# A change to a kernel

A Trainium2 kernel in raw Bass. Each change is traced through the code before it is run; then its result is given, and at the end why.

## The inputs

From the reference program:

~~~python
D_MODEL = 1024
BATCH = 1
SEQ = 1024
DEPTH = 1
ATTN_HEADS = 8
KV_HEADS = 2
HEAD_DIM = 64
ATTN_WIDTH = ATTN_HEADS * HEAD_DIM
KV_WIDTH = KV_HEADS * HEAD_DIM
CONV_CHANNELS = D_MODEL - ATTN_WIDTH
MIX_WIDTH = ATTN_WIDTH + CONV_CHANNELS
IN_WIDTH = ATTN_WIDTH + 2 * KV_WIDTH + 2 * CONV_CHANNELS
CONV_KERNEL = 31
WINDOW = 128
BLOCK = 128
ROPE_THETA = 10000.0
PEER_HEADS = 8
N_KEYS = 128
N_EXPERTS = N_KEYS * N_KEYS
PEER_QDIM = 256
PEER_TOPK = 16
PEER_BLOCK = 128
EPS = 1e-6
NEG = -1e30
kernel_name = "hymba_conformer_swa_peer_block"
_drawn_inputs = setup_inputs
def setup_inputs(seed: int = 0) -> dict:
    key = jax.random.key(seed)
    ks = jax.random.split(key, 20)
    f32 = jnp.float32
    L = DEPTH
    def gain(k, n):
        return (1.0 + 0.02 * jax.random.normal(k, (L, n), f32))
    return {
        "x": jax.random.normal(ks[0], (BATCH, SEQ, D_MODEL), f32),
        "norm_mix_g": gain(ks[1], D_MODEL),
        "w_in": jax.random.normal(ks[2], (L, D_MODEL, IN_WIDTH), f32) * D_MODEL ** -0.5,
        "conv_w": jax.random.normal(ks[3], (L, CONV_KERNEL, CONV_CHANNELS), f32) * CONV_KERNEL ** -0.5,
        "conv_b": 0.02 * jax.random.normal(ks[4], (L, CONV_CHANNELS), f32),
        "conv_ln_g": gain(ks[5], CONV_CHANNELS),
        "conv_ln_b": 0.02 * jax.random.normal(ks[6], (L, CONV_CHANNELS), f32),
        "attn_sinks": 0.5 * jax.random.normal(ks[7], (L, ATTN_HEADS), f32),
        "attn_out_g": gain(ks[8], ATTN_WIDTH),
        "conv_out_g": gain(ks[9], CONV_CHANNELS),
        "w_out": jax.random.normal(ks[10], (L, MIX_WIDTH, D_MODEL), f32) * (0.5 * MIX_WIDTH ** -0.5),
        "norm_ffn_g": gain(ks[11], D_MODEL),
        "peer_w_q": jax.random.normal(ks[12], (L, D_MODEL, PEER_HEADS * PEER_QDIM), f32) * D_MODEL ** -0.5,
        "peer_sub_keys": jax.random.normal(ks[13], (L, PEER_HEADS, 2, N_KEYS, PEER_QDIM // 2), f32) * (PEER_QDIM // 2) ** -0.5,
        "peer_u": jax.random.normal(ks[14], (L, N_EXPERTS, D_MODEL), f32) * D_MODEL ** -0.5,
        "peer_v": jax.random.normal(ks[15], (L, N_EXPERTS, D_MODEL), f32) * 0.5,
        "final_norm_g": (1.0 + 0.02 * jax.random.normal(ks[16], (D_MODEL,), f32)),
    }
def setup_inputs(seed=0):
    import zlib
    import numpy as np
    out = dict(_drawn_inputs(seed))
    spreads = {}
    factors = {'conv_ln_b': 2.792,
     'attn_sinks': 8.0,
     'attn_out_g': 2.986,
     'conv_out_g': 2.864,
     'final_norm_g': 2.86}
    for name, (base, spread) in spreads.items():
        noise = np.random.default_rng([zlib.crc32(name.encode()), seed]).standard_normal(out[name].shape)
        drawn = base * np.exp(spread * noise) if base else spread * noise
        out[name] = __import__('jax').numpy.asarray(drawn.astype(out[name].dtype))
    for name, factor in factors.items():
        out[name] = (out[name] * factor).astype(out[name].dtype)
    return out
~~~

## The kernel

This version passes the check below. Parts that the changes do not touch are left out, as marked.

~~~python
from contextlib import ExitStack
import concourse.bass as bass
from concourse import mybir
P = 128
D = 1024
T = 1024
DK = D // P
NT = T // P
HEADS, KVH, HD = 8, 2, 64
GQ = HEADS // KVH
CONV = 512
CC = CONV // P
TAPS = 31
PH = 8
HP = 2 * PH
NKEY = 128
TOPK = 16
EPS = 1e-6
NEG = -1e30
LOWEST = -3.0e38
HALF = T // 2
HT = HALF // P
SUB = 32
HOT = 8
HQ = HOT // 4
BLOCKS = P // HOT
RAW = 4
ROWS = 2
ROWS_CREDIT = ROWS * HQ
BANKS = 2
WIDE = 4
NCAND = WIDE * TOPK + (TOPK - WIDE) * WIDE
UNITS = 2 * HP
ALONE = 20
SPREAD = 3
MIXED_TILES = 4
STEPS_PICK = 14
EARLY_STEPS = 7
LATE_STEPS = {0: 7, 1: 8, 2: 9, 3: 10, 4: 11, 6: 12, 8: 13}
INDEX_AFTER = (2, 4)
TURN_AFTER = 9
GC = 4
NG = NKEY // GC
CH_GATE, CH_K, CH_V, CH_Q = 0, 8, 9, 10
NCH = 14
C_ID, C_ONE, C_IOTA, C_ROT, C_MASK0, C_MASK, C_COS, C_SIN = 0, 128, 256, 384, 512, 768, 1024, 2048
C_END = 3072
G_MIX, G_FFN, G_ATT, G_CONV, B_CONV, LN_G, LN_B, SINK, CW = 0, 8, 16, 20, 24, 28, 32, 36, 44
G_EPS = CW + CC * TAPS
G_END = G_EPS + 1
F32 = mybir.dt.float32
F32R = mybir.dt.float32r
U32 = mybir.dt.uint32
BF16 = mybir.dt.bfloat16
ALU = mybir.AluOpType
ACT = mybir.ActivationFunctionType
AX = mybir.AxisListType
def decoder_block(nc, x, xT, w_in, w_out, w_q, keysT, uT, v_tab, consts, params, final_g, out):
    gates = nc.dram_tensor("gates", (2, NG, P, HALF // SUB, GC, SUB), F32, kind="Internal").ap()
# ... lines 60 to 62 left out
    def sb(name, shape, dt=F32, where=ctx):
        return where.enter_context(nc.sbuf_tensor(name, shape, dt))
    def sem(name):
        return ctx.enter_context(nc.semaphore(name))
    with ctx:
        acc = sb("acc", [P, NT, D])
        hnT = sb("hnT", [P, DK, T])
        con = sb("con", [P, C_COS])
        par = sb("par", [P, G_END])
# ... lines 72 to 76 left out
        wide = sb("wide", [P, DK, T], where=early)
        wbuf = sb("wbuf", [P, 4, DK, P], where=early)
        ubuf = sb("ubuf", [P, CC, T + TAPS - 1], where=early)
# ... lines 80 to 84 left out
        vv = sb("vv", [P, NT + 1, P], where=early)
        sm = sb("sm", [P, 3, GQ, 2 * P], where=early)
        pT = sb("pT", [P, 2 * GQ, P], where=early)
        att = sb("att", [P, 4, 6, GQ], where=early)
        tap = sb("tap", [P, 2, T], where=early)
        early.close()
        o_all = ubuf[:, :, :].rearrange("p c t -> p (c t)")[:, 0:NT * 512].rearrange("p (n d) -> p n d", n=NT)
        mid = ExitStack()
        s16 = sb("s16", [P, NT, HP, TOPK], where=mid)
        i16 = sb("i16", [P, NT, HP, TOPK], U32, where=mid)
        i16f = i16[:, :, :, :].bitcast(F32)
        wqbuf = sb("wqbuf", [P, 4, DK, P], where=mid)
        keys = sb("keys", [P, HP, NKEY], where=mid)
# ... lines 98 to 135 left out
        ps = ctx.enter_context(nc.psum_tensor("ps", [P, 8, 512], F32))
        sq4 = [P, PH, TOPK, TOPK]
        c4 = cand[:, :, :].rearrange("p h (a b) -> p h a b", a=TOPK)
        c4b = cand2[:, :, :].rearrange("p h (a b) -> p h a b", a=TOPK)
        def bank2(b):
            return ps[:, b:b + 2, :].rearrange("p b n -> p (b n)")
        consts_in, rope_in, params_in = sem("consts_in"), sem("rope_in"), sem("params_in")
        xT_in = [sem(f"xT_in{k}") for k in range(DK)]
        x_in = sem("x_in")
        w_in_slot = [sem(f"w_in_slot{k}") for k in range(4)]
        wq_in_slot = [sem(f"wq_in_slot{k}") for k in range(4)]
        wout_in, keys_in = sem("wout_in"), sem("keys_in")
        def sems(names):
            return [sem(n) for n in names.split()]
        pads_ready, sq_ready, sq_used, rms_root, hn_ready = sems("pads_ready sq_ready sq_used rms_root hn_ready")
        proj_ready = sem("proj_ready")
        pair_free = [sem("pair_free0"), sem("pair_free1")]
        raw_ready, rot_ready, rope_done, v_copied = sems("raw_ready rot_ready rope_done v_copied")
        gate_out, conv_dve, conv_pool = sems("gate_out conv_dve conv_pool")
        ln_sum, ln_stat, ln_y, ln_sq, ln_used = sems("ln_sum ln_stat ln_y ln_sq ln_used")
        sc_ready, sm_ready, sc_free, p_ready, pt_ready, pt_copied, o_ready, o_done = sems(
            "sc_ready sm_ready sc_free p_ready pt_ready pt_copied o_ready o_done")
        ao_root, ao_rec, ao_scaled, ao_t, ao_mixed = sems("ao_root ao_rec ao_scaled ao_t ao_mixed")
        wo_ready, h_ready, h_root, h_rec, h_scaled, h_t, hnT_ready = sems(
            "wo_ready h_ready h_root h_rec h_scaled h_t hnT_ready")
# ... lines 161 to 171 left out
        op_ready, op_free = sems("op_ready op_free")
        f_root, f_ready, fg_in = sems("f_root f_ready fg_in")
        f_out = [sem("f_out0"), sem("f_out1")]
        block = ctx.enter_context(nc.Block())
        STEPS = [(n, g) for n in range(NT) for g in range(KVH)]
        NS = len(STEPS)
        PAIR = [0, 2] * (NCH // 2)
        @block.sync
        def _(sp):
            sp.dma_start(con[:, :], consts[:, 0:C_COS]).then_inc(consts_in, 16)
            sp.dma_start(par[:, :], params).then_inc(params_in, 16)
            for k in range(DK):
                sp.dma_start(wide[:, k, :], xT[:, k, :]).then_inc(xT_in[k], 16)
            for c in range(4):
                sp.dma_start(wbuf[:, c, :, :], w_in[c]).then_inc(w_in_slot[c], 16)
            sp.dma_start(rope[:, :, :], consts[:, C_COS:C_END].rearrange("p (s t) -> p s t", s=2)).then_inc(rope_in, 16)
            for c in range(4, NCH):
                sp.wait_ge(proj_ready, c - 3)
                sp.dma_start(wbuf[:, c % 4, :, :], w_in[c]).then_inc(w_in_slot[c % 4], 16)
            sp.dma_start(acc[:, :, :], x.rearrange("(n p) d -> p n d", p=P)).then_inc(x_in, 16)
            sp.wait_ge(proj_ready, NCH)
            sp.dma_start(wide[:, :, :], w_out).then_inc(wout_in, 16)
            sp.wait_ge(wo_ready, NT)
            sp.dma_start(keys[:, :, :], keysT).then_inc(keys_in, 16)
            def load_wq(m):
                if m >= 4:
                    sp.wait_ge(q_ready, m - 3)
                sp.dma_start(wqbuf[:, m % 4, :, :], w_q[m % HP]).then_inc(wq_in_slot[m % 4], 16)
            def write_gates(half, m, s):
                sp.wait_ge(gp_free, (half * (HALF // SUB) + m + 1) * (SUB // 4) + BANKS)
                sp.dma_start(gates[half, :, :, m, :, :].rearrange("g p c t -> p g (c t)") if isinstance(m, int) else
                             gates[half, :, :, bass.ds(m, 1), :, :].rearrange("g p o c t -> p g (o c t)"),
                             gbuf[:, s, :, :].rearrange("p (g c) t -> p g (c t)", c=GC)).then_inc(gates_out[s], 16)
# ... lines 205 to 217 left out
            def load_gates(half, g):
                sp.dma_start(gt[:, :, :, :], gates[half, g]).then_inc(g_in, 16)
# ... lines 220 to 247 left out
        @block.gpsimd
        def _(pool):
            nc.gpsimd.memset(ubuf[:, :, 0:TAPS - 1], 0.0)
            nc.gpsimd.memset(kT[:, 0:P], 0.0)
            nc.gpsimd.memset(vv[:, 0, :], 0.0).then_inc(pads_ready, 1)
            pool.wait_ge(pads_ready, 1)
            for c in (0, CC - 1):
                u, y = ubuf[:, c, TAPS - 1:], hnT[:, 4 + c, :]
                pool.wait_ge(gate_out, 2 * c + 2)
                nc.gpsimd.tensor_tensor(u, u, y, ALU.mult)
                pool.drain()
                nc.gpsimd.tensor_scalar(y, ubuf[:, c, 0:T], par[:, CW + c * TAPS:CW + c * TAPS + 1],
                                        par[:, B_CONV + c:B_CONV + c + 1], ALU.mult, ALU.add)
                for k in range(1, TAPS):
                    nc.gpsimd.tensor_scalar(tap[:, k % 2, :], ubuf[:, c, k:k + T],
                                            par[:, CW + c * TAPS + k:CW + c * TAPS + k + 1], 0.0, ALU.mult, ALU.add)
                    pool.drain()
                    nc.gpsimd.tensor_tensor(y, y, tap[:, k % 2, :], ALU.add)
                pool.drain()
                pool.sem_inc(conv_pool, 1)
            pool.sem_inc(hot_scaled, RAW)
            def index(i, d):
                it = i16f[:, bass.ds(i, 1) if not isinstance(i, int) else slice(i, i + 1), :, :].rearrange("p o (h s) k -> p (o h) s k", s=2)
                cc = (c4, c4b)[d]
                pool.wait_ge(dig_ready, i * 2 + d + 1)
                nc.gpsimd.tensor_tensor(cc, cc, it[:, :, d, :].unsqueeze(2).to_broadcast(sq4), ALU.mult).then_inc(idx_ready, 1)
            def tile(i, u, ahead=2):
                for b in range(BLOCKS):
                    n = i * BLOCKS + b
                    pool.wait_ge(hot_eq, n + 1)
                    pool.wait_ge(gp_ready, (n + 1) * HQ)
                    gate = selG[:, u, b * HOT:(b + 1) * HOT].rearrange("p (c e) -> p c e", e=2)
                    nc.gpsimd.tensor_tensor(hot[:, b % ROWS, 1, :, :].rearrange("p (c e) k -> p c e k", e=2),
                                            marks[:, b % RAW, 1, :, :, :].rearrange("p c k e -> p c e k"),
                                            gate.unsqueeze(3).to_broadcast([P, HOT // 2, 2, NKEY]),
                                            ALU.mult).then_inc(hot_scaled, 1)
                    if ahead and b in INDEX_AFTER:
                        index(i + 1, INDEX_AFTER.index(b))
            for d in range(2):
                index(0, d)
            with pool.Fori(0, NT // 2 - 1) as j:
                for u in range(2):
                    tile(j * 2 + u, u)
            tile(NT - 2, 0, ahead=1)
            tile(NT - 1, 1, ahead=0)
        @block.scalar
        def _(act):
            for k in range(DK):
                act.wait_ge(xT_in[k], 16)
                if k >= 2:
                    act.wait_ge(sq_used, k - 1)
                nc.scalar.activation(tmp[:, k % 2, :], wide[:, k, :], ACT.Square).then_inc(sq_ready, 1)
            act.wait_ge(sq_used, DK)
            act.wait_ge(params_in, 16)
            nc.scalar.activation(rb[:, :], bank2(0), ACT.Sqrt, bias=par[:, G_EPS:G_END], scale=1.0 / D).then_inc(rms_root, 1)
            def copy_raw(r, blk):
                act.wait_ge(proj_ready, blk + 1)
                if r >= 2:
                    act.wait_ge(rope_done, r - 1)
                nc.scalar.copy(tmp[:, r % 2, :], bank2(2 * (blk % 2))).then_inc(raw_ready, 1)
            for c in range(CC):
                act.wait_ge(proj_ready, CH_GATE + 2 * c + 1)
                nc.scalar.copy(ubuf[:, c, TAPS - 1:], bank2(0)).then_inc(gate_out, 1)
                act.wait_ge(proj_ready, CH_GATE + 2 * c + 2)
                nc.scalar.activation(hnT[:, 4 + c, :], bank2(2), ACT.Sigmoid).then_inc(gate_out, 1)
            copy_raw(0, CH_K)
            act.wait_ge(proj_ready, CH_V + 1)
            nc.scalar.copy(vv[:, 1:NT + 1, :].rearrange("p n d -> p (n d)"), bank2(2 * (CH_V % 2))).then_inc(v_copied, 1)
            for j in range(GQ):
                copy_raw(1 + j, CH_Q + j)
            def probs(s):
                act.wait_ge(sm_ready, s + 1)
                for j in range(GQ):
                    nc.scalar.activation(sm[:, s % 3, j, :], sm[:, s % 3, j, :], ACT.Exp, bias=att[:, s % 4, 1, j:j + 1],
                                         accum_out=att[:, s % 4, 3, j:j + 1])
                nc.scalar.activation(att[:, s % 4, 4, :], att[:, s % 4, 2, :], ACT.Exp).then_inc(p_ready, 1)
            for s in range(NS + 1):
                if s < NS:
                    probs(s)
                if s:
                    act.wait_ge(pt_ready, s)
                    if s >= 2:
                        act.wait_ge(o_ready, s - 1)
                    nc.scalar.copy(pT[:, :, :].rearrange("p j q -> p (j q)"), bank2(4)).then_inc(pt_copied, 1)
            act.wait_ge(ln_sum, 1)
            nc.scalar.mul(rb[:, :], bank2(0), 1.0 / CONV).then_inc(ln_stat, 1)
            def squares(c, k, waits):
                act.wait_ge(ln_y, waits)
                if k >= 2:
                    act.wait_ge(ln_used, k - 1)
                nc.scalar.activation(tmp[:, k % 2, :], hnT[:, 4 + c, :], ACT.Square).then_inc(ln_sq, 1)
            for c in range(CC):
                squares(c, c, c + 1)
            act.wait_ge(ln_used, CC)
            nc.scalar.activation(rb[:, :], bank2(2), ACT.Sqrt, bias=par[:, G_EPS:G_END], scale=1.0 / CONV).then_inc(ln_stat, 1)
            for c in range(CC):
                act.wait_ge(ln_y, CC + c + 1)
                y = hnT[:, 4 + c, :]
                nc.scalar.activation(y, y, ACT.Silu, bias=par[:, LN_B + c:LN_B + c + 1], scale=par[:, LN_G + c:LN_G + c + 1])
                act.drain()
                if CC + c >= 2:
                    act.wait_ge(ln_used, CC + c - 1)
                nc.scalar.activation(tmp[:, c % 2, :], y, ACT.Square).then_inc(ln_sq, 1)
            act.wait_ge(ln_used, 2 * CC)
            nc.scalar.activation(rb[:, :], bank2(0), ACT.Sqrt, bias=par[:, G_EPS:G_END], scale=1.0 / CONV).then_inc(ln_stat, 1)
            for n in range(NT):
                act.wait_ge(o_done, 2 * n + 2)
                nc.scalar.activation(tmp2[:, 0:512], o_all[:, n, :], ACT.Square, accum_out=small[:, n:n + 1])
                act.drain()
# ... lines 357 to 359 left out
            for n in range(NT):
                nc.scalar.mul(o_all[:, n, :], o_all[:, n, :], small[:, 16 + n:17 + n]).then_inc(ao_scaled, 1)
            def root(n):
                act.wait_ge(h_ready, n + 1)
                nc.scalar.activation(tmp2[:, :], acc[:, n, :], ACT.Square, accum_out=small[:, 24 + n:25 + n])
                act.drain()
                nc.scalar.activation(small[:, 32 + n:33 + n], small[:, 24 + n:25 + n], ACT.Sqrt,
                                     bias=par[:, G_EPS:G_END], scale=1.0 / D).then_inc(h_root, 1)
            for n in range(NT):
                root(n)
                act.wait_ge(h_rec, n + 1)
                if n >= 2:
                    act.wait_ge(h_t, n - 1)
                nc.scalar.mul(tmp[:, n % 2, :], acc[:, n, :], small[:, 40 + n:41 + n]).then_inc(h_scaled, 1)
            def copy_query(m):
                act.wait_ge(q_ready, m + 1)
                if m >= 2:
                    act.wait_ge(ks_ready, m - 1)
                nc.scalar.copy(qc[:, m % 2, :], ps[:, m % 2, :]).then_inc(q_copied, 1)
            def exps(i):
                act.wait_ge(best_ready, i + 1)
                nc.scalar.activation(best[:, :, :], best[:, :, :], ACT.Exp).then_inc(exp_ready, 1)
            def selected(i, u):
                act.wait_ge(selT_ps, i + 1)
                nc.scalar.copy(selI[:, u, :, :, :], ps[:, 5, 0:2 * P].rearrange("p (d b t) -> p b d t", d=2, b=BLOCKS))
                nc.scalar.copy(selG[:, u, :], ps[:, 5, 2 * P:3 * P]).then_inc(selT_ready, 1)
            def plain(i, b):
                n = i * BLOCKS + b
                act.wait_ge(hot_eq, n + 1)
                act.wait_ge(gp_ready, (n + 1) * HQ)
                nc.scalar.copy(hot[:, b % ROWS, 0, :, :].rearrange("p (c e) k -> p c e k", e=2),
                               marks[:, b % RAW, 0, :, :, :].rearrange("p c k e -> p c e k")).then_inc(hot_plain, 1)
            def gather(i, b):
                m = b * HOT // SUB
                s = m % 2
                if b * HOT % SUB == 0:
                    act.wait_ge(gates_out[s], (i * (P // SUB // 2) + m // 2) * 16)
                for e in range(HQ):
                    t0 = b * HOT % SUB + e * 4
                    act.wait_ge(gp_ready, (i * BLOCKS + b) * HQ + e + 1 + ROWS_CREDIT)
                    nc.scalar.copy(gbuf[:, s, :, t0:t0 + 4].rearrange("p i t -> p t i"),
                                   ps[:, 6 + e, :].rearrange("p (t i) -> p t i", t=4)).then_inc(gp_free, 1)
# ... lines 402 to 431 left out
            def split_u(half, g, c):
                act.wait_ge(u_in[c % 2], 16 * (half * (NKEY // 2) + g * (GC // 2) + c // 2 + 1))
                nc.scalar.copy(uh[:, c % 2, :, :].rearrange("p k e -> p (k e)"), u_raw[:, c % 2, :]).then_inc(uh_ready, 1)
            def group(half, g, first=False, last=False):
                n0 = half * NKEY + g * GC
                if not first:
                    act.wait_ge(op_ready, (half * NG + g) * 8)
                for c in range(GC):
                    n = n0 + c
                    act.wait_ge(v_in[c], 16 * (half * NG + g + 1))
                    nc.scalar.copy(vh[:, c, :], v_raw[:, c, :]).then_inc(vh_ready, 1)
                    act.wait_ge(hp_ready, n + 1)
                    if not first or c >= 2:
                        act.wait_ge(wl_ready, n - 1)
                    nc.scalar.activation(hg[:, c % 2, :], ps[:, c % 2, :], ACT.Gelu).then_inc(gelu_ready, 1)
                    act.wait_ge(w_ready, n + 1)
                    nc.scalar.copy(wh[:, c, :], hg[:, c % 2, :]).then_inc(wh_ready, 1)
                    if c < 2:
                        split_u(half, g, c + 2)
                    elif not last:
                        split_u(half, g + 1, c - 2)
            for half in range(2):
                if half:
                    act.wait_ge(hp_ready, NKEY)
                for k in range(DK):
                    nc.scalar.copy(xh[:, k, :], hnT[:, k, half * HALF:(half + 1) * HALF]).then_inc(xh_ready, 1)
                split_u(half, 0, 0)
                split_u(half, 0, 1)
# ... lines 460 to 471 left out
        def _(dve):
            dve.wait_ge(rms_root, 1)
            nc.vector.reciprocal(rb[:, :], rb[:, :])
            dve.drain()
            for k in range(DK):
                nc.vector.scalar_tensor_tensor(out=wide[:, k, :], in0=wide[:, k, :], scalar=par[:, G_MIX + k:G_MIX + k + 1],
                                               in1=rb[:, :], op0=ALU.mult, op1=ALU.mult).then_inc(hn_ready, 1)
            dve.wait_ge(pads_ready, 1)
            for c in range(1, CC - 1):
                y = hnT[:, 4 + c, :]
                u = ubuf[:, c, TAPS - 1:]
                dve.wait_ge(gate_out, 2 * c + 2)
                nc.vector.tensor_tensor(u, u, y, ALU.mult)
                dve.drain()
                nc.vector.tensor_scalar(y, ubuf[:, c, 0:T], par[:, CW + c * TAPS:CW + c * TAPS + 1],
                                        par[:, B_CONV + c:B_CONV + c + 1], ALU.mult, ALU.add)
                dve.drain()
                with dve.Fori(0, (TAPS - 1) // 5) as r:
                    for j in range(5):
                        k = r * 5 + j + 1
                        nc.vector.scalar_tensor_tensor(out=y, in0=ubuf[:, c, bass.ds(k, T)],
                                                       scalar=par[:, bass.ds(k + CW + c * TAPS, 1)], in1=y,
                                                       op0=ALU.mult, op1=ALU.add)
                        dve.drain()
                dve.sem_inc(conv_dve, 1)
            dve.wait_ge(rope_in, 16)
            for r in range(1 + GQ):
                dst = kT[:, P:P + T] if r == 0 else qT[:, r - 1, :]
                dve.wait_ge(raw_ready, r + 1)
                nc.vector.tensor_tensor(dst, tmp[:, r % 2, :], rope[:, 0, :], ALU.mult)
                dve.wait_ge(rot_ready, r + 1)
                nc.vector.tensor_tensor(tmp2[:, :], bank2(4), rope[:, 1, :], ALU.mult)
                dve.drain()
                nc.vector.tensor_tensor(dst, dst, tmp2[:, :], ALU.add).then_inc(rope_done, 1)
            def soft(s):
                n, g = STEPS[s]
                b, m = s % 4, s % 3
                mask = con[:, C_MASK0:C_MASK0 + 2 * P] if n == 0 else con[:, C_MASK:C_MASK + 2 * P]
                sink = par[:, SINK + g * GQ:SINK + (g + 1) * GQ]
                dve.wait_ge(sc_ready, s + 1)
                if s >= 3:
                    dve.wait_ge(pt_ready, s - 2)
                nc.vector.scalar_tensor_tensor(
                    out=sm[:, m, :, :], in0=bank2(2 * (s % 2)).rearrange("p (j k) -> p j k", j=GQ), scalar=float(HD) ** -0.5,
                    in1=mask.unsqueeze(1).to_broadcast([P, GQ, 2 * P]), op0=ALU.mult, op1=ALU.add).then_inc(sc_free, 1)
                dve.drain()
                nc.vector.tensor_reduce(att[:, b, 0, :], sm[:, m, :, :], AX.X, ALU.max)
                dve.drain()
                nc.vector.tensor_tensor(att[:, b, 0, :], att[:, b, 0, :], sink, ALU.max)
                dve.drain()
                nc.vector.tensor_scalar(att[:, b, 1, :], att[:, b, 0, :], -1.0, None, ALU.mult)
                nc.vector.tensor_tensor(att[:, b, 2, :], sink, att[:, b, 0, :], ALU.subtract).then_inc(sm_ready, 1)
            def weighted(s):
                n, g = STEPS[s]
                b = s % 4
                dve.wait_ge(o_ready, s + 1)
                nc.vector.tensor_tensor(att[:, b, 3, :], att[:, b, 3, :], att[:, b, 4, :], ALU.add)
                dve.drain()
                nc.vector.reciprocal(att[:, b, 5, :], att[:, b, 3, :])
                dve.drain()
                if s == 0:
                    dve.wait_ge(conv_pool, 1)
                if s == 2 * 6:
                    dve.wait_ge(conv_pool, 2)
                nc.vector.tensor_tensor(
                    o_all[:, n, g * 256:(g + 1) * 256].rearrange("p (j d) -> p j d", j=GQ),
                    ps[:, 6 + s % 2, 0:256].rearrange("p (j d) -> p j d", j=GQ),
                    att[:, b, 5, :].unsqueeze(2).to_broadcast([P, GQ, HD]), ALU.mult).then_inc(o_done, 1)
            for s in range(NS + 2):
                if s < NS:
                    soft(s)
                if s >= 2:
                    weighted(s - 2)
            dve.wait_ge(ln_stat, 1)
            for c in range(CC):
                y = hnT[:, 4 + c, :]
                nc.vector.tensor_tensor(y, y, rb[:, :], ALU.subtract).then_inc(ln_y, 1)
            dve.wait_ge(ln_stat, 2)
            nc.vector.reciprocal(rb[:, :], rb[:, :])
            dve.drain()
            for c in range(CC):
                y = hnT[:, 4 + c, :]
                nc.vector.tensor_tensor(y, y, rb[:, :], ALU.mult).then_inc(ln_y, 1)
            dve.wait_ge(ln_stat, 3)
            nc.vector.reciprocal(rb[:, :], rb[:, :])
            dve.drain()
            for c in range(CC):
                y = hnT[:, 4 + c, :]
                nc.vector.scalar_tensor_tensor(out=y, in0=y, scalar=par[:, G_CONV + c:G_CONV + c + 1], in1=rb[:, :],
                                               op0=ALU.mult, op1=ALU.mult).then_inc(ln_y, 1)
            dve.wait_ge(ao_root, 1)
            nc.vector.reciprocal(small[:, 16:24], small[:, 8:16]).then_inc(ao_rec, 1)
            for n in range(NT):
                dve.wait_ge(ao_t, n + 1)
                nc.vector.tensor_tensor(
                    hnT[:, 0:4, n * P:(n + 1) * P], ps[:, 4 + n % 2, :].rearrange("p (m t) -> p m t", m=4),
                    par[:, G_ATT:G_ATT + 4].unsqueeze(2).to_broadcast([P, 4, P]), ALU.mult).then_inc(ao_mixed, 1)
            def normed(n):
                dve.wait_ge(h_t, n + 1)
                nc.vector.tensor_tensor(
                    hnT[:, :, n * P:(n + 1) * P], bank2(4 + 2 * (n % 2)).rearrange("p (m t) -> p m t", m=DK),
                    par[:, G_FFN:G_FFN + DK].unsqueeze(2).to_broadcast([P, DK, P]), ALU.mult).then_inc(hnT_ready, 1)
            dve.wait_ge(x_in, 16)
            for n in range(NT):
                dve.wait_ge(wo_ready, n + 1)
                nc.vector.tensor_tensor(acc[:, n, :], acc[:, n, :], bank2(2 * (n % 2)), ALU.add).then_inc(h_ready, 1)
                if n:
                    normed(n - 1)
                dve.wait_ge(h_root, n + 1)
                nc.vector.reciprocal(small[:, 40 + n:41 + n], small[:, 32 + n:33 + n]).then_inc(h_rec, 1)
            normed(NT - 1)
            def scan(m, part):
                c, t0 = m % HP, m // HP * HT
                sv = ps[:, 2 + m % 2, :].rearrange("p (n k) -> p n k", n=HT)
# ... lines 586 to 716 left out
            def low_u(half, g, c):
                n = half * NKEY + g * GC + c
                dve.wait_ge(uh_ready, n + 1)
                nc.vector.tensor_tensor(ul[:, c % 2, :, :].rearrange("p k e -> p (k e)"), u_raw[:, c % 2, :],
                                        uh[:, c % 2, :, :].rearrange("p k e -> p (k e)").bitcast(F32),
                                        ALU.subtract).then_inc(ul_ready, 1)
            def group(half, g, first=False, last=False):
                n0 = half * NKEY + g * GC
                for c in range(GC):
# ... lines 726 to 732 left out
                    nc.vector.tensor_tensor(hg[:, c % 2, :].rearrange("p (s t) -> p s t", t=SUB),
                                            hg[:, c % 2, :].rearrange("p (s t) -> p s t", t=SUB),
                                            gt[:, :, c, :], ALU.mult).then_inc(w_ready, 1)
                    dve.wait_ge(wh_ready, n + 1)
                    nc.vector.tensor_tensor(wl[:, c, :], hg[:, c % 2, :], wh[:, c, :].bitcast(F32),
# ... lines 738 to 742 left out
                for k in range(8):
                    dve.wait_ge(op_ready, (half * NG + g) * 8 + k + 1)
                    dst = acc[:, half * HT + k % HT, (k // HT) * 512:(k // HT + 1) * 512]
                    nc.vector.tensor_tensor(dst, dst, ps[:, 2 + k % 4, :], ALU.add).then_inc(op_free, 1)
            for half in range(2):
                for k in range(DK):
# ... lines 749 to 762 left out
            for n in range(NT):
                if n >= 2:
                    dve.wait_ge(f_out[n % 2], 16 * (n // 2))
                nc.vector.scalar_tensor_tensor(out=fo[:, n % 2, :], in0=acc[:, n, :], scalar=small[:, 16 + n:17 + n],
                                               in1=fg[:, :], op0=ALU.mult, op1=ALU.mult).then_inc(f_ready, 1)
        @block.tensor
        def _(pe):
            mm = nc.tensor.matmul
            pe.wait_ge(consts_in, 16)
            def sum_rows(bank, src, k, n):
                for hb in range(2):
                    last = mm(ps[:, bank + hb, :], ones, src[:, hb * 512:(hb + 1) * 512], start=k == 0, stop=k == n - 1)
                return last
            for k in range(DK):
                pe.wait_ge(sq_ready, k + 1)
                sum_rows(0, tmp[:, k % 2, :], k, DK).then_inc(sq_used, 1)
            def rotate(r):
                pe.wait_ge(raw_ready, r + 1)
                if r:
                    pe.wait_ge(rope_done, r)
                for hb in range(2):
                    last = mm(ps[:, 4 + hb, :], con[:, C_ROT:C_ROT + P], tmp[:, r % 2, hb * 512:(hb + 1) * 512],
                              start=True, stop=True)
                last.then_inc(rot_ready, 1)
            pe.wait_ge(rms_root, 1)
            for blk in range(NCH):
                pe.wait_ge(w_in_slot[blk % 4], 16 * (blk // 4 + 1))
                back = blk - 2
                if 0 <= back < CH_K:
                    pe.wait_ge(gate_out, back + 1)
                elif back == CH_K:
                    pe.wait_ge(raw_ready, 1)
                elif back == CH_V:
                    pe.wait_ge(v_copied, 1)
                elif back >= CH_Q:
                    pe.wait_ge(raw_ready, back - CH_Q + 2)
                w = wbuf[:, blk % 4, :, :]
                if blk == CH_V:
# ... lines 801 to 804 left out
                else:
                    for k in range(DK):
                        if blk == 0:
                            pe.wait_ge(hn_ready, k + 1)
                        for hb in range(2):
                            last = mm(ps[:, 2 * (blk % 2) + hb, :], w[:, k, :], wide[:, k, hb * 512:(hb + 1) * 512],
                                      start=k == 0, stop=k == DK - 1)
                last.then_inc(proj_ready, 1)
                if blk == CH_V:
                    rotate(0)
                if blk > CH_Q:
                    rotate(blk - CH_Q)
            def scores(s):
                n, g = STEPS[s]
                if s >= 2:
                    pe.wait_ge(sc_free, s - 1)
                for j in range(GQ):
                    last = mm(ps[:, 2 * (s % 2) + j // 2, (j % 2) * 256:(j % 2 + 1) * 256],
                              qT[g * HD:(g + 1) * HD, j, n * P:(n + 1) * P], kT[g * HD:(g + 1) * HD, n * P:n * P + 2 * P],
                              start=True, stop=True)
                last.then_inc(sc_ready, 1)
            rotate(GQ)
            pe.wait_ge(rope_done, 1 + GQ)
            pe.wait_ge(pads_ready, 1)
            def turn_probs(s):
                pe.wait_ge(p_ready, s + 1)
                if s:
                    pe.wait_ge(pt_copied, s)
                for j in range(2 * GQ):
                    last = nc.tensor.transpose(ps[:, 4 + j // 4, (j % 4) * P:(j % 4 + 1) * P],
                                               sm[:, s % 3, j // 2, (j % 2) * P:(j % 2 + 1) * P], ident)
                last.then_inc(pt_ready, 1)
            def weigh(s):
                n, g = STEPS[s]
                pe.wait_ge(pt_copied, s + 1)
                if s >= 2:
                    pe.wait_ge(o_done, s - 1)
                for j in range(GQ):
                    for kb in range(2):
                        last = mm(ps[:, 6 + s % 2, j * HD:(j + 1) * HD], pT[:, 2 * j + kb, :],
                                  vv[:, n + kb, g * HD:(g + 1) * HD], start=kb == 0, stop=kb == 1)
                last.then_inc(o_ready, 1)
            scores(0)
            scores(1)
            for s in range(NS):
                turn_probs(s)
                if s + 2 < NS:
                    scores(s + 2)
                weigh(s)
            pe.wait_ge(sc_free, NS)
            pe.wait_ge(conv_dve, CC - 2)
            pe.wait_ge(conv_pool, 2)
            for c in range(CC):
                last = sum_rows(0, hnT[:, 4 + c, :], c, CC)
            last.then_inc(ln_sum, 1)
            for r, bank in ((0, 2), (1, 0)):
                for c in range(CC):
                    pe.wait_ge(ln_sq, r * CC + c + 1)
                    sum_rows(bank, tmp[:, c % 2, :], c, CC).then_inc(ln_used, 1)
            for n in range(NT):
                pe.wait_ge(ao_scaled, n + 1)
                if n >= 2:
                    pe.wait_ge(ao_mixed, n - 1)
                for m in range(4):
                    last = nc.tensor.transpose(ps[:, 4 + n % 2, m * P:(m + 1) * P], o_all[:, n, m * P:(m + 1) * P], ident)
                last.then_inc(ao_t, 1)
            def turn(n):
                pe.wait_ge(h_scaled, n + 1)
                if n >= 2:
                    pe.wait_ge(hnT_ready, n - 1)
                for m in range(DK):
                    last = nc.tensor.transpose(ps[:, 4 + 2 * (n % 2) + m // 4, (m % 4) * P:(m % 4 + 1) * P],
                                               tmp[:, n % 2, m * P:(m + 1) * P], ident)
                last.then_inc(h_t, 1)
            pe.wait_ge(wout_in, 16)
            pe.wait_ge(ln_y, 3 * CC)
            pe.wait_ge(ao_mixed, NT)
            for n in range(NT):
# ... lines 883 to 892 left out
            def key_scores(m):
                pe.wait_ge(q_copied, m + 1)
                if m >= 2:
                    pe.wait_ge(ks_free, m - 1)
                for n in range(HT):
                    last = mm(ps[:, 2 + m % 2, n * P:(n + 1) * P], qc[:, m % 2, n * P:(n + 1) * P], keys[:, m % HP, :],
                              start=True, stop=True)
                last.then_inc(ks_ready, 1)
            def query(m, k0, k1):
                if k0 == 0:
                    pe.wait_ge(wq_in_slot[m % 4], 16 * (m // 4 + 1))
                    if m >= 2:
                        pe.wait_ge(q_copied, m - 1)
                t0 = m // HP * HALF
                for k in range(k0, k1):
                    last = mm(ps[:, m % 2, :], wqbuf[:, m % 4, k, :], hnT[:, k, t0:t0 + HALF], start=k == 0, stop=k == DK - 1)
                if k1 == DK:
                    last.then_inc(q_ready, 1)
# ... lines 911 to 918 left out
            def turn_selected(i):
                pe.wait_ge(sel_ready, i + 1)
                for d in range(3):
                    last = nc.tensor.transpose(ps[:, 5, d * P:(d + 1) * P], sel3[:, d, :], ident)
                last.then_inc(selT_ps, 1)
# ... lines 924 to 950 left out
            def group(half, g, first=False):
                G = half * NG + g
# ... lines 953 to 963 left out
                def second(k, cs):
                    tt, dh = k % HT, k // HT
                    for c in cs:
                        for w, v in ((wh, vh), (wh, vl), (wl, vh)):
                            last = mm(ps[:, 2 + k % 4, :], w[:, c, tt * P:(tt + 1) * P], v[:, c, dh * 512:(dh + 1) * 512],
                                      start=c == 0 and w is wh and v is vh, stop=c == GC - 1 and w is wl)
                    return last
# ... lines 971 to 988 left out
_INS = ["x", "norm_mix_g", "w_in", "conv_w", "conv_b", "conv_ln_g", "conv_ln_b", "attn_sinks", "attn_out_g",
        "conv_out_g", "w_out", "norm_ffn_g", "peer_w_q", "peer_sub_keys", "peer_u", "peer_v", "final_norm_g"]
def constants():
# ... lines 992 to 1006 left out
    con[:, C_COS:C_COS + T] = np.tile(np.cos(ang.astype(np.float64)), (P // half, 1))
    con[:, C_SIN:C_SIN + T] = np.tile(np.sin(ang.astype(np.float64)), (P // half, 1))
    return con
def kernel(**inputs):
# ... lines 1011 to 1014 left out
    def rows(m):
        return m.reshape(m.shape[0] // P, P, -1).transpose(1, 0, 2)
    def cols(v):
        return v.reshape(-1, P).T
    x = a["x"].reshape(T, D)
    w_in = a["w_in"][0]
    q_cols = np.arange(HEADS * HD).reshape(KVH, GQ, HD).transpose(1, 0, 2).reshape(GQ, P)
    blocks = []
    for c in range(CC):
        blocks += [np.arange(768 + c * P, 768 + (c + 1) * P), np.arange(1280 + c * P, 1280 + (c + 1) * P)]
    blocks += [np.arange(512, 640), np.arange(640, 768), *q_cols]
    w_blocks = np.stack([rows(w_in[:, b]) for b in blocks])
    w_q = np.stack([rows(b) for b in np.split(a["peer_w_q"][0], HP, axis=1)])
    keysT = a["peer_sub_keys"][0].reshape(HP, NKEY, P).transpose(2, 0, 1)
    uT = a["peer_u"][0].reshape(NKEY, P, DK, P).transpose(0, 3, 2, 1).reshape(NKEY, P, D)
    v_tab = a["peer_v"][0].reshape(NKEY, P, D)
    conv_w = a["conv_w"][0].T.reshape(CC, P, TAPS).transpose(1, 0, 2).reshape(P, CC * TAPS)
    params = np.concatenate(
        [cols(a["norm_mix_g"][0]), cols(a["norm_ffn_g"][0]), cols(a["attn_out_g"][0]), cols(a["conv_out_g"][0]),
         cols(a["conv_b"][0]), cols(a["conv_ln_g"][0]), cols(a["conv_ln_b"][0]),
         np.tile(a["attn_sinks"][0][None, :], (P, 1)), conv_w, np.full((P, 1), EPS, np.float32)], axis=1)
# ... lines 1036 to 1040 left out
    for name, v in data.items():
        arrays[f"in_{name}"] = np.ascontiguousarray(v)
        args.append(nc.dram_tensor(f"in_{name}", v.shape, mybir.dt.from_np(v.dtype), kind="ExternalInput").ap())
    args.append(nc.dram_tensor("out_y", (T, D), F32, kind="ExternalOutput").ap())
# ... lines 1045 to 1048 left out
~~~

## The check

Each version is built for the chip and then run in the instruction-level simulator with its race detector on. The run must end, and the outputs must be finite and agree with the reference within bounds. A version can fail by a data race, a semaphore race, a deadlock, NaN or inf, wrong values, a read of memory that it has not written, or a refusal by the build. The simulator fills memory that was never written with NaN and refuses most reads of bytes that still belong to an earlier tile.

## Change 1, to the kernel above

~~~diff
--- before.py
+++ after.py
@@ -41,8 +41,13 @@
 TURN_AFTER = 9
 GC = 4
 NG = NKEY // GC
-CH_GATE, CH_K, CH_V, CH_Q = 0, 8, 9, 10
+CH_GATE = (0, 2, 10, 12)
+CH_K, CH_V, CH_Q = 4, 5, 6
 NCH = 14
+NCH_ALONE = 12
+LAST_C = CC - 1
+CONV_STEP = 9
+CONV_TAPS = 5
 C_ID, C_ONE, C_IOTA, C_ROT, C_MASK0, C_MASK, C_COS, C_SIN = 0, 128, 256, 384, 512, 768, 1024, 2048
 C_END = 3072
 G_MIX, G_FFN, G_ATT, G_CONV, B_CONV, LN_G, LN_B, SINK, CW = 0, 8, 16, 20, 24, 28, 32, 36, 44
@@ -88,7 +93,7 @@
         att = sb("att", [P, 4, 6, GQ], where=early)
         tap = sb("tap", [P, 2, T], where=early)
         early.close()
-        o_all = ubuf[:, :, :].rearrange("p c t -> p (c t)")[:, 0:NT * 512].rearrange("p (n d) -> p n d", n=NT)
+        o_all = acc[:, HT:NT, :].rearrange("p n (e d) -> p (n e) d", e=2)
         mid = ExitStack()
         s16 = sb("s16", [P, NT, HP, TOPK], where=mid)
         i16 = sb("i16", [P, NT, HP, TOPK], U32, where=mid)
@@ -141,7 +146,7 @@
             return ps[:, b:b + 2, :].rearrange("p b n -> p (b n)")
         consts_in, rope_in, params_in = sem("consts_in"), sem("rope_in"), sem("params_in")
         xT_in = [sem(f"xT_in{k}") for k in range(DK)]
-        x_in = sem("x_in")
+        x_in = [sem("x_in0"), sem("x_in1")]
         w_in_slot = [sem(f"w_in_slot{k}") for k in range(4)]
         wq_in_slot = [sem(f"wq_in_slot{k}") for k in range(4)]
         wout_in, keys_in = sem("wout_in"), sem("keys_in")
@@ -151,7 +156,7 @@
         proj_ready = sem("proj_ready")
         pair_free = [sem("pair_free0"), sem("pair_free1")]
         raw_ready, rot_ready, rope_done, v_copied = sems("raw_ready rot_ready rope_done v_copied")
-        gate_out, conv_dve, conv_pool = sems("gate_out conv_dve conv_pool")
+        gate_out, conv_dve, conv_pool, part_ready, part_out = sems("gate_out conv_dve conv_pool part_ready part_out")
         ln_sum, ln_stat, ln_y, ln_sq, ln_used = sems("ln_sum ln_stat ln_y ln_sq ln_used")
         sc_ready, sm_ready, sc_free, p_ready, pt_ready, pt_copied, o_ready, o_done = sems(
             "sc_ready sm_ready sc_free p_ready pt_ready pt_copied o_ready o_done")
@@ -175,7 +180,9 @@
         block = ctx.enter_context(nc.Block())
         STEPS = [(n, g) for n in range(NT) for g in range(KVH)]
         NS = len(STEPS)
-        PAIR = [0, 2] * (NCH // 2)
+        PART_STEPS = 9
+        def out_bank(s):
+            return 7 if s >= PART_STEPS and s % 2 else 6
         @block.sync
         def _(sp):
             sp.dma_start(con[:, :], consts[:, 0:C_COS]).then_inc(consts_in, 16)
@@ -188,9 +195,11 @@
             for c in range(4, NCH):
                 sp.wait_ge(proj_ready, c - 3)
                 sp.dma_start(wbuf[:, c % 4, :, :], w_in[c]).then_inc(w_in_slot[c % 4], 16)
-            sp.dma_start(acc[:, :, :], x.rearrange("(n p) d -> p n d", p=P)).then_inc(x_in, 16)
-            sp.wait_ge(proj_ready, NCH)
+            sp.dma_start(acc[:, 0:HT, :], x[0:HALF, :].rearrange("(n p) d -> p n d", p=P)).then_inc(x_in[0], 16)
+            sp.wait_ge(part_ready, 4)
             sp.dma_start(wide[:, :, :], w_out).then_inc(wout_in, 16)
+            sp.wait_ge(ao_t, NT)
+            sp.dma_start(acc[:, HT:NT, :], x[HALF:T, :].rearrange("(n p) d -> p n d", p=P)).then_inc(x_in[1], 16)
             sp.wait_ge(wo_ready, NT)
             sp.dma_start(keys[:, :, :], keysT).then_inc(keys_in, 16)
             def load_wq(m):
@@ -251,7 +260,7 @@
             nc.gpsimd.memset(kT[:, 0:P], 0.0)
             nc.gpsimd.memset(vv[:, 0, :], 0.0).then_inc(pads_ready, 1)
             pool.wait_ge(pads_ready, 1)
-            for c in (0, CC - 1):
+            for c in (0, 2):
                 u, y = ubuf[:, c, TAPS - 1:], hnT[:, 4 + c, :]
                 pool.wait_ge(gate_out, 2 * c + 2)
                 nc.gpsimd.tensor_tensor(u, u, y, ALU.mult)
@@ -305,16 +314,28 @@
                 if r >= 2:
                     act.wait_ge(rope_done, r - 1)
                 nc.scalar.copy(tmp[:, r % 2, :], bank2(2 * (blk % 2))).then_inc(raw_ready, 1)
-            for c in range(CC):
-                act.wait_ge(proj_ready, CH_GATE + 2 * c + 1)
+            def gated(c):
+                act.wait_ge(proj_ready, CH_GATE[c] + 1)
                 nc.scalar.copy(ubuf[:, c, TAPS - 1:], bank2(0)).then_inc(gate_out, 1)
-                act.wait_ge(proj_ready, CH_GATE + 2 * c + 2)
+                act.wait_ge(proj_ready, CH_GATE[c] + 2)
                 nc.scalar.activation(hnT[:, 4 + c, :], bank2(2), ACT.Sigmoid).then_inc(gate_out, 1)
+            gated(0)
+            gated(1)
             copy_raw(0, CH_K)
             act.wait_ge(proj_ready, CH_V + 1)
             nc.scalar.copy(vv[:, 1:NT + 1, :].rearrange("p n d -> p (n d)"), bank2(2 * (CH_V % 2))).then_inc(v_copied, 1)
             for j in range(GQ):
                 copy_raw(1 + j, CH_Q + j)
+            gated(2)
+            def copy_part(j):
+                act.wait_ge(part_ready, j + 1)
+                t0 = j % 2 * HALF
+                dst = ubuf[:, LAST_C, TAPS - 1 + t0:TAPS - 1 + t0 + HALF] if j < 2 else hnT[:, 4 + LAST_C, t0:t0 + HALF]
+                nc.scalar.copy(dst, ps[:, 7, :]).then_inc(part_out, 1)
+                if j == 3:
+                    act.drain()
+                    y = hnT[:, 4 + LAST_C, :]
+                    nc.scalar.activation(y, y, ACT.Sigmoid).then_inc(gate_out, 2)
             def probs(s):
                 act.wait_ge(sm_ready, s + 1)
                 for j in range(GQ):
@@ -329,6 +350,8 @@
                     if s >= 2:
                         act.wait_ge(o_ready, s - 1)
                     nc.scalar.copy(pT[:, :, :].rearrange("p j q -> p (j q)"), bank2(4)).then_inc(pt_copied, 1)
+                if s % 2 == 0 and 2 <= s <= 8:
+                    copy_part(s // 2 - 1)
             act.wait_ge(ln_sum, 1)
             nc.scalar.mul(rb[:, :], bank2(0), 1.0 / CONV).then_inc(ln_stat, 1)
             def squares(c, k, waits):
@@ -477,23 +500,27 @@
                 nc.vector.scalar_tensor_tensor(out=wide[:, k, :], in0=wide[:, k, :], scalar=par[:, G_MIX + k:G_MIX + k + 1],
                                                in1=rb[:, :], op0=ALU.mult, op1=ALU.mult).then_inc(hn_ready, 1)
             dve.wait_ge(pads_ready, 1)
-            for c in range(1, CC - 1):
-                y = hnT[:, 4 + c, :]
+            def gate_values(c):
                 u = ubuf[:, c, TAPS - 1:]
                 dve.wait_ge(gate_out, 2 * c + 2)
-                nc.vector.tensor_tensor(u, u, y, ALU.mult)
+                nc.vector.tensor_tensor(u, u, hnT[:, 4 + c, :], ALU.mult)
+            def first_tap(c):
                 dve.drain()
-                nc.vector.tensor_scalar(y, ubuf[:, c, 0:T], par[:, CW + c * TAPS:CW + c * TAPS + 1],
+                nc.vector.tensor_scalar(hnT[:, 4 + c, :], ubuf[:, c, 0:T], par[:, CW + c * TAPS:CW + c * TAPS + 1],
                                         par[:, B_CONV + c:B_CONV + c + 1], ALU.mult, ALU.add)
+            def add_tap(c, k):
+                y = hnT[:, 4 + c, :]
                 dve.drain()
-                with dve.Fori(0, (TAPS - 1) // 5) as r:
-                    for j in range(5):
-                        k = r * 5 + j + 1
-                        nc.vector.scalar_tensor_tensor(out=y, in0=ubuf[:, c, bass.ds(k, T)],
-                                                       scalar=par[:, bass.ds(k + CW + c * TAPS, 1)], in1=y,
-                                                       op0=ALU.mult, op1=ALU.add)
-                        dve.drain()
-                dve.sem_inc(conv_dve, 1)
+                nc.vector.scalar_tensor_tensor(out=y, in0=ubuf[:, c, bass.ds(k, T)],
+                                               scalar=par[:, bass.ds(k + CW + c * TAPS, 1)], in1=y,
+                                               op0=ALU.mult, op1=ALU.add)
+            gate_values(1)
+            first_tap(1)
+            with dve.Fori(0, (TAPS - 1) // 5) as r:
+                for j in range(5):
+                    add_tap(1, r * 5 + j + 1)
+            dve.drain()
+            dve.sem_inc(conv_dve, 1)
             dve.wait_ge(rope_in, 16)
             for r in range(1 + GQ):
                 dst = kT[:, P:P + T] if r == 0 else qT[:, r - 1, :]
@@ -529,19 +556,23 @@
                 dve.drain()
                 nc.vector.reciprocal(att[:, b, 5, :], att[:, b, 3, :])
                 dve.drain()
-                if s == 0:
-                    dve.wait_ge(conv_pool, 1)
-                if s == 2 * 6:
-                    dve.wait_ge(conv_pool, 2)
                 nc.vector.tensor_tensor(
                     o_all[:, n, g * 256:(g + 1) * 256].rearrange("p (j d) -> p j d", j=GQ),
-                    ps[:, 6 + s % 2, 0:256].rearrange("p (j d) -> p j d", j=GQ),
+                    ps[:, out_bank(s), 0:256].rearrange("p (j d) -> p j d", j=GQ),
                     att[:, b, 5, :].unsqueeze(2).to_broadcast([P, GQ, HD]), ALU.mult).then_inc(o_done, 1)
-            for s in range(NS + 2):
+            for s in range(NS + 1):
                 if s < NS:
                     soft(s)
-                if s >= 2:
-                    weighted(s - 2)
+                if s:
+                    weighted(s - 1)
+                if s == CONV_STEP:
+                    gate_values(LAST_C)
+                    first_tap(LAST_C)
+                elif s > CONV_STEP:
+                    for k in range(1 + (s - CONV_STEP - 1) * CONV_TAPS, min(TAPS, 1 + (s - CONV_STEP) * CONV_TAPS)):
+                        add_tap(LAST_C, k)
+            dve.drain()
+            dve.sem_inc(conv_dve, 1)
             dve.wait_ge(ln_stat, 1)
             for c in range(CC):
                 y = hnT[:, 4 + c, :]
@@ -571,8 +602,8 @@
                 nc.vector.tensor_tensor(
                     hnT[:, :, n * P:(n + 1) * P], bank2(4 + 2 * (n % 2)).rearrange("p (m t) -> p m t", m=DK),
                     par[:, G_FFN:G_FFN + DK].unsqueeze(2).to_broadcast([P, DK, P]), ALU.mult).then_inc(hnT_ready, 1)
-            dve.wait_ge(x_in, 16)
             for n in range(NT):
+                dve.wait_ge(x_in[n // HT], 16)
                 dve.wait_ge(wo_ready, n + 1)
                 nc.vector.tensor_tensor(acc[:, n, :], acc[:, n, :], bank2(2 * (n % 2)), ALU.add).then_inc(h_ready, 1)
                 if n:
@@ -785,7 +816,7 @@
                               start=True, stop=True)
                 last.then_inc(rot_ready, 1)
             pe.wait_ge(rms_root, 1)
-            for blk in range(NCH):
+            for blk in range(NCH_ALONE):
                 pe.wait_ge(w_in_slot[blk % 4], 16 * (blk // 4 + 1))
                 back = blk - 2
                 if 0 <= back < CH_K:
@@ -812,7 +843,7 @@
                 last.then_inc(proj_ready, 1)
                 if blk == CH_V:
                     rotate(0)
-                if blk > CH_Q:
+                if CH_Q < blk <= CH_Q + GQ:
                     rotate(blk - CH_Q)
             def scores(s):
                 n, g = STEPS[s]
@@ -823,7 +854,7 @@
                               qT[g * HD:(g + 1) * HD, j, n * P:(n + 1) * P], kT[g * HD:(g + 1) * HD, n * P:n * P + 2 * P],
                               start=True, stop=True)
                 last.then_inc(sc_ready, 1)
-            rotate(GQ)
+            pe.wait_ge(gate_out, 6)
             pe.wait_ge(rope_done, 1 + GQ)
             pe.wait_ge(pads_ready, 1)
             def turn_probs(s):
@@ -837,19 +868,36 @@
             def weigh(s):
                 n, g = STEPS[s]
                 pe.wait_ge(pt_copied, s + 1)
-                if s >= 2:
+                if s == PART_STEPS:
+                    pe.wait_ge(part_out, 4)
+                elif s > PART_STEPS:
                     pe.wait_ge(o_done, s - 1)
+                elif s:
+                    pe.wait_ge(o_done, s)
                 for j in range(GQ):
                     for kb in range(2):
-                        last = mm(ps[:, 6 + s % 2, j * HD:(j + 1) * HD], pT[:, 2 * j + kb, :],
+                        last = mm(ps[:, out_bank(s), j * HD:(j + 1) * HD], pT[:, 2 * j + kb, :],
                                   vv[:, n + kb, g * HD:(g + 1) * HD], start=kb == 0, stop=kb == 1)
                 last.then_inc(o_ready, 1)
+            def project_part(j, part):
+                blk = NCH_ALONE + j // 2
+                if part == 0:
+                    pe.wait_ge(w_in_slot[blk % 4], 16 * (blk // 4 + 1))
+                    if j:
+                        pe.wait_ge(part_out, j)
+                for k in range(part * DK // 2, (part + 1) * DK // 2):
+                    last = mm(ps[:, 7, :], wbuf[:, blk % 4, k, :], wide[:, k, j % 2 * HALF:(j % 2 + 1) * HALF],
+                              start=k == 0, stop=k == DK - 1)
+                if part:
+                    last.then_inc(part_ready, 1)
             scores(0)
             scores(1)
             for s in range(NS):
                 turn_probs(s)
                 if s + 2 < NS:
                     scores(s + 2)
+                if s < 8:
+                    project_part(s // 2, s % 2)
                 weigh(s)
             pe.wait_ge(sc_free, NS)
             pe.wait_ge(conv_dve, CC - 2)
@@ -1019,10 +1067,8 @@
     x = a["x"].reshape(T, D)
     w_in = a["w_in"][0]
     q_cols = np.arange(HEADS * HD).reshape(KVH, GQ, HD).transpose(1, 0, 2).reshape(GQ, P)
-    blocks = []
-    for c in range(CC):
-        blocks += [np.arange(768 + c * P, 768 + (c + 1) * P), np.arange(1280 + c * P, 1280 + (c + 1) * P)]
-    blocks += [np.arange(512, 640), np.arange(640, 768), *q_cols]
+    gated = [np.arange(g + c * P, g + (c + 1) * P) for c in range(CC) for g in (768, 1280)]
+    blocks = gated[0:4] + [np.arange(512, 640), np.arange(640, 768), *q_cols] + gated[4:]
     w_blocks = np.stack([rows(w_in[:, b]) for b in blocks])
     w_q = np.stack([rows(b) for b in np.split(a["peer_w_q"][0], HP, axis=1)])
     keysT = a["peer_sub_keys"][0].reshape(HP, NKEY, P).transpose(2, 0, 1)
~~~

### Trace

**Step 1. The hunks.**
1. Constants: `CH_GATE` becomes a tuple, K/V/Q move to blocks 4, 5, 6–9, and `NCH_ALONE`, `LAST_C`, `CONV_STEP`, `CONV_TAPS` are new.
2. `o_all` moves from `ubuf` to `acc[:, HT:NT, :]`.
3. `x_in` becomes two semaphores; `part_ready` and `part_out` are new.
4. `PAIR` goes; `out_bank` picks PSUM bank 6 or 7.
5. Sync: x is loaded in two halves; `w_out` waits on `part_ready`.
6. Pool convolves channels 0 and 2.
7. Scalar: `gated(0..2)`, then `copy_part` from bank 7.
8. Vector: channel 1 convolves early, channel 3 inside the softmax loop; `weighted` lags by one step, not two.
9. Tensor: 12 blocks up front, blocks 12 and 13 as four parts in bank 7.
10. Host: weight blocks are reordered.

**Step 2. Do blocks match their consumers?** `blocks = gated[0:4] + [...K, V, q...] + gated[4:]`. `gated` alternates the 768 and 1280 ranges. Blocks 0–3 are channels 0 and 1, 4 is K, 5 is V, 6–9 are Q, 10–11 are channel 2, 12–13 are channel 3. `CH_GATE = (0, 2, 10, 12)` agrees. Parities hold: K uses bank pair 0, V pair 2, blocks 10/11 pairs 0/2 as `gated` reads. The V matmul lines are left out, but V keeps odd parity (9, now 5).

**Step 3. Reuse of projection banks.** Blocks 2–5 wait `gate_out` 1–4. Block 6 waits `raw_ready` 1 and block 7 `v_copied`. Blocks 8, 9, 10, 11 wait `raw_ready` 2, 3, 4, 5 through `back - CH_Q + 2`. Each names the copy of the block two earlier. `rotate(0)` follows block 5 and `rotate(1..4)` follow blocks 7–10. `rotate(4)` needs `copy_raw(4, 9)`, which needs `proj_ready` 10 and `rope_done` 3: both come earlier. Then `scores(0)` overwrites banks 0–1 and `scores(1)` 2–3; `pe.wait_ge(gate_out, 6)` covers both reads of `gated(2)`, and `rope_done` 5 covers banks 4–5.

**Step 4. Weights for blocks 12 and 13.** Sync loads c=12 after `proj_ready` 9 (block 8 finished with slot 0) and c=13 after 10. The waits in `project_part` are 16*(12//4+1)=64 and 64: four loads per slot. `wide` must survive until the last part; `sp.wait_ge(part_ready, 4)` precedes the `w_out` load. No remaining printed wait expects `proj_ready` above 12.

**Step 5. Bank 7 by parts.** At s=0, part 0 takes k 0–3, at s=1 k 4–7 with `start=k == 0`, `stop=k == DK - 1`. Matmuls in between go to banks 0–6, so does any clear the written bits? The Trainium skill's PSUM page confines a first matmul's clearing to its own 2 KiB bank, so the open group survives. Part j ends at s=2j+1; scalar copies it at its step 2j+2; part j begins with `pe.wait_ge(part_out, j)`, that is 1, 2, 3 for j=1, 2, 3. `weigh(9)` first uses bank 7 and waits `part_out` 4.

**Step 6. Output banks.** Steps 0–8 all use bank 6, and `weigh(s)` waits `o_done` s, the read of the previous step. `weigh(10)` uses bank 6 last held by step 8 and waits `o_done` 9; `weigh(11)` uses bank 7 held by step 9 and waits 10. `weighted` reads the same `out_bank(s)`.

**Step 7. Can these waits form a cycle?** Tensor at s=2: `turn_probs(2)` needs `p_ready` 3 and `pt_copied` 2, both at scalar step 2, whose `o_ready` 1 comes from `weigh(0)`. `project_part(1, 0)` needs `part_out` 1, scalar's next instruction, for which `part_ready` 1 was posted at s=1. `weigh(2)` needs `pt_copied` 3: scalar step 3, needing `soft(3)`, which follows `weighted(1)`, satisfied by `weigh(1)`.
At s=7 the fourth part precedes `weigh(7)`; scalar step 8 copies pT first (`pt_copied` 8) and then waits `part_ready` 4. Vector step 9 does `soft(9)`, `weighted(8)`, then waits `gate_out` 8, posted at scalar step 8. At s=16 `weighted(15)` needs only `weigh(15)`. No cycle appears.

**Step 8. Channel 3's data.** `copy_part` 0–1 fill `ubuf[:, 3, 30:1054]`, 2–3 fill `hnT[:, 7, :]`; the drain stands between the last copy and the in-place Sigmoid. `then_inc(gate_out, 2)` lifts 6 to 8, matching 2*3+2. Is an increment of 2 legal? The Trainium skill's overview says compute semaphores increment by 1, yet `pool.sem_inc(hot_scaled, RAW)` raises one by 4; that is a different instruction form, so a little doubt remains. Only scalar increments `gate_out`, so no other increment can meet the wait.

**Step 9. Tap coverage and ordering.** s=10 gives k 1–5, s=12 gives 11–15, s=15 gives 26–30, and s=16 `range(31, 31)` is empty: 30 taps. The highest slice is 30+1024=1054, exactly `T + TAPS - 1`. Each `add_tap` drains before reading `y`; `first_tap` drains after `gate_values`. In the loop for channel 1 the drain comes first, and one stands after it before `sem_inc`. `bass.ds` with a plain integer k is new in static use; the page describing `ts` allows plain integers, and nothing printed shows `ds` rejecting one. `conv_dve` reaches 2 = `CC - 2`; Pool posts `conv_pool` 2.

**Step 10. Shorter lag.** `weighted(s-1)` follows `soft(s)`, so `att` slots (s-1)%4 and s%4 differ. `soft(s)` reuses slot s%4 after `weighted(s-4)`. `sm` still waits `pt_ready` s-2. Sums in `att[..., 3, :]` come with `p_ready`, which precedes `o_ready` through the tensor engine.

**Step 11. `o_all` inside `acc`.** [P, 4, 1024] regroups to [P, 8, 512] with uniform step 512, 16 KiB per partition. The first x load touches only `acc[:, 0:HT]`. The second overwrites `o_all` after `ao_t` 8, posted after each tile's transposes; those follow `ao_scaled`, which follows all scalar squares and all vector writes. Vector's adds wait `x_in[n // HT]`. Sync issues this load before `wo_ready` NT, and `wout_in` earlier still, so tensor's output loop cannot starve. The deleted `conv_pool` waits guarded `ubuf` aliasing, which is gone. Later tiles over `ubuf` are first written after `wo_ready` 8, hence after all convolution.

**Step 12. Weighing.** No printed line gives a fault. The riskiest new access is the reload of `acc[:, HT:NT, :]` over `o_all`, closed by `sp.wait_ge(ao_t, NT)`; next is bank 7's handover, closed by `pe.wait_ge(part_out, 4)`. Residual doubt rests on the builder's acceptance of the increment of 2 and the integer `ds`. The forecast is a pass.

Verdict before the run: it passes the check (chance of passing: 85 in 100).

### Result

The version passed the check.

## Why change 1 passed

A near version failed with a data race:

~~~text
PsumBankConflict: PSUM bank conflict (core 0): PE WRITE(ps) and the earlier DVE READ(ps) both use PSUM bank 6, partitions 0-31, and nothing orders them: the earlier instruction is DVE instruction #74 and engine PE is only synchronized with DVE instructions through #71.
Prior Instruction I-2853 : DVE TensorTensor out=[dt.float32@acc_set+4096:[[8192, 128], [1, 256]]] in=[dt.float32@ps_set+3072:[[4096, 128], [1, 256]], dt.float32@att_set+20:[[96, 128], [1, 4], [0, 64]]] op=AluOpType.mult  update:S[o_done]++1
[cut]
~~~

From that version to this one:

~~~diff
--- before.py
+++ after.py
@@ -48,5 +48,5 @@
 LAST_C = CC - 1
 CONV_STEP = 9
-CONV_TAPS = 4
+CONV_TAPS = 5
 C_ID, C_ONE, C_IOTA, C_ROT, C_MASK0, C_MASK, C_COS, C_SIN = 0, 128, 256, 384, 512, 768, 1024, 2048
 C_END = 3072
@@ -181,5 +181,7 @@
         STEPS = [(n, g) for n in range(NT) for g in range(KVH)]
         NS = len(STEPS)
-        PAIR = [0, 2] * (NCH // 2)
+        PART_STEPS = 9
+        def out_bank(s):
+            return 7 if s >= PART_STEPS and s % 2 else 6
         @block.sync
         def _(sp):
@@ -557,11 +559,11 @@
                 nc.vector.tensor_tensor(
                     o_all[:, n, g * 256:(g + 1) * 256].rearrange("p (j d) -> p j d", j=GQ),
-                    ps[:, 6, s % 2 * 256:(s % 2 + 1) * 256].rearrange("p (j d) -> p j d", j=GQ),
+                    ps[:, out_bank(s), 0:256].rearrange("p (j d) -> p j d", j=GQ),
                     att[:, b, 5, :].unsqueeze(2).to_broadcast([P, GQ, HD]), ALU.mult).then_inc(o_done, 1)
-            for s in range(NS + 2):
+            for s in range(NS + 1):
                 if s < NS:
                     soft(s)
-                if s >= 2:
-                    weighted(s - 2)
+                if s:
+                    weighted(s - 1)
                 if s == CONV_STEP:
                     gate_values(LAST_C)
@@ -867,9 +869,13 @@
                 n, g = STEPS[s]
                 pe.wait_ge(pt_copied, s + 1)
-                if s >= 2:
+                if s == PART_STEPS:
+                    pe.wait_ge(part_out, 4)
+                elif s > PART_STEPS:
                     pe.wait_ge(o_done, s - 1)
+                elif s:
+                    pe.wait_ge(o_done, s)
                 for j in range(GQ):
                     for kb in range(2):
-                        last = mm(ps[:, 6, s % 2 * 256 + j * HD:s % 2 * 256 + (j + 1) * HD], pT[:, 2 * j + kb, :],
+                        last = mm(ps[:, out_bank(s), j * HD:(j + 1) * HD], pT[:, 2 * j + kb, :],
                                   vv[:, n + kb, g * HD:(g + 1) * HD], start=kb == 0, stop=kb == 1)
                 last.then_inc(o_ready, 1)
~~~

The easiest place to break was PSUM bank 6, which consecutive steps share because bank 7 holds channel 3's projection parts until `part_out` reaches 4.

The near version gave odd and even steps separate columns of `ps[:, 6, ...]` and waited `o_done` s-1 only from s=2. That wait covers `weighted(s-2)`, not the read of `weighted(s-1)`.

The message's DVE read starts at `ps_set+3072`, which is 6*512, takes 256 columns, and writes `acc_set+4096`, the start of `o_all`. With `att_set+20` (slot 0, row 5) it is `weighted(0)`. The PE write is cut; it is likely `weigh(1)`, which waited on no `o_done` there. Disjoint columns do not help: the message names the bank and partitions, and the Trainium skill's PSUM page says two engines collide on one bank and quadrant even at disjoint columns. A chip would suffer only if the two overlapped in time (not run).

In this version `elif s:` with `pe.wait_ge(o_done, s)` makes `weigh(1)` to `weigh(8)` follow the previous step's read. From step 9 `out_bank` alternates 7 and 6: `weigh(9)` waits `pe.wait_ge(part_out, 4)`, and later steps wait `o_done` s-1, the last reader of the same bank: `weigh(10)` waits 9, which is `weighted(8)`.

The trace in hindsight. The forecast was right. Step 6 decided it: bank 6 for steps 0 to 8 behind `o_done` s, then alternation behind s-1, exactly the order that the near version lacked. Step 5 closed bank 7.

The result settles, for the build and the simulator, the doubts of steps 8 and 9: `then_inc(gate_out, 2)` and `bass.ds` with an integer k were accepted. It settles nothing about the chip.

Step 11's claim on later tiles over `ubuf` rests on a layout partly left out, and step 2's V parity on left-out matmul lines.

To carry over. When a change puts successive PSUM results of a matmul loop into one bank, check that each write waits for the other engine's read of the previous result in that bank; separate columns in the bank are not enough.
